# A change to a kernel

A Trainium2 kernel in raw Bass for eight cores. Each change is traced through the code before it is run; then its result is given, and at the end why.

## The inputs

From the reference program:

~~~python
D_MODEL = 1024
BATCH = 8
SEQ = 8192
DEPTH = 2
DEC_BATCH = 32
DEC_SEQ = 64
PAST_LEN = 4096
CHUNK = 64
MLP_CHUNK = 128
HEAD_DIM = 64
D_A = 512
N_HEADS_A = D_A // HEAD_DIM
D_B = 256
POOL_WINDOWS = (2, 4, 8, 16)
N_POOL_GROUPS = len(POOL_WINDOWS)
POOL_GROUP_DIM = D_B // N_POOL_GROUPS
POOL_STATE = max(POOL_WINDOWS) - 1
D_C = 256
N_HEADS_C = D_C // HEAD_DIM
CONV_W = 3
D_MIX = D_A + D_B + D_C
D_IN = 2 * D_A + D_B + 3 * D_C
D_FF = -(-8 * D_MODEL // (3 * 256)) * 256
ALPHA = (2 * DEPTH) ** 0.25
BETA = (8 * DEPTH) ** -0.25
LN_EPS = 1e-5
kernel_name = 'hybrid_stream_gmlp_pool_shortconv_step'
def setup_inputs(seed: int = 0) -> dict:
    key = jax.random.key(seed)
    ks = jax.random.split(key, 24)
    f32 = jnp.float32
    nrm = lambda k, shp, sc: jax.random.normal(k, shp, f32) * sc
    return {
        'x_prompt': nrm(ks[0], (BATCH, SEQ, D_MODEL), 1.0),
        'x_sample': nrm(ks[1], (DEC_BATCH, DEC_SEQ, D_MODEL), 1.0),
        'state_pool': nrm(ks[2], (DEPTH, DEC_BATCH, POOL_STATE, D_B), 1.0),
        'state_conv': nrm(ks[3], (DEPTH, DEC_BATCH, CONV_W - 1, D_C), 1.0),
        'ln_mix_g': 1.0 + nrm(ks[4], (DEPTH, D_MODEL), 0.02),
        'ln_mix_b': nrm(ks[5], (DEPTH, D_MODEL), 0.02),
        'w_in': nrm(ks[6], (DEPTH, D_MODEL, D_IN), D_MODEL ** -0.5),
        'v_norm_g': 1.0 + nrm(ks[7], (DEPTH, D_A), 0.02),
        'v_norm_b': nrm(ks[8], (DEPTH, D_A), 0.02),
        'w_spatial': nrm(ks[9], (DEPTH, N_HEADS_A, MLP_CHUNK, MLP_CHUNK), MLP_CHUNK ** -0.5),
        'b_spatial': 1.0 + nrm(ks[10], (DEPTH, N_HEADS_A, MLP_CHUNK), 0.02),
        'w_pool': nrm(ks[11], (DEPTH, N_POOL_GROUPS, POOL_GROUP_DIM, POOL_GROUP_DIM), POOL_GROUP_DIM ** -0.5),
        'pool_scale': 1.0 + nrm(ks[12], (DEPTH, D_B), 0.1),
        'conv_w': nrm(ks[13], (DEPTH, CONV_W, D_C), CONV_W ** -0.5),
        'w_out': nrm(ks[14], (DEPTH, D_MIX, D_MODEL), BETA * D_MIX ** -0.5),
        'ln_ffn_g': 1.0 + nrm(ks[15], (DEPTH, D_MODEL), 0.02),
        'ln_ffn_b': nrm(ks[16], (DEPTH, D_MODEL), 0.02),
        'w_gate': nrm(ks[17], (DEPTH, D_MODEL, D_FF), D_MODEL ** -0.5),
        'w_up': nrm(ks[18], (DEPTH, D_MODEL, D_FF), D_MODEL ** -0.5),
        'w_down': nrm(ks[19], (DEPTH, D_FF, D_MODEL), BETA * D_FF ** -0.5),
    }
~~~

## The kernel

This version passes the check below. Parts that the changes do not touch are left out, as marked.

~~~python
import contextlib
import numpy as np
import concourse.bass as bass
import concourse.mybir as mybir
from concourse.bass_utils import run_bass_kernel_spmd
F32 = mybir.dt.float32
F16 = mybir.dt.float16
AF = mybir.ActivationFunctionType
ALU = mybir.AluOpType
D = 1024
DFF = 2816
NFC = 22
# ... lines 13 to 16 left out
LEAD = 4
# ... lines 18 to 22 left out
    def __init__(self, sem, step=1):
        self.sem = sem
# ... lines 25 to 27 left out
    def up(self, key):
        self.n += self.step
        self.table[key] = self.n
        return self.step
# ... lines 32 to 37 left out
    def wait_ge(self, sig, key):
        v = sig.at(key)
        if self.seen.get(sig, 0) < v:
            self.seen[sig] = v
            self.eng.wait_ge(sig.sem, v)
# ... lines 43 to 47 left out
class Banks:
# ... lines 49 to 52 left out
    def take(self, gate, key, sig, sigkey, bank=None):
        b = self.n % 8 if bank is None else bank
        self.n = b + 1
        if self.gone[b] is not None:
            gate.wait_ge(*self.gone[b])
        self.gone[b] = (sig, sigkey)
        self.where[key] = b
        return b
# ... lines 61 to 68 left out
def make_blocks():
    blocks = []
    for bi in range(NB):
        subs = []
# ... lines 73 to 81 left out
def unit_tables():
    first = [("V", 0), ("V", 1)] + [("F", n) for n in ("xb", "gc", "h", "u01", "u23", "gb")] + [("O", j) for j in range(4)]
# ... lines 84 to 94 left out
def build():
# ... lines 96 to 105 left out
    ln_mix_g = din("ln_mix_g", [2, D]); ln_mix_b = din("ln_mix_b", [2, D])
# ... lines 107 to 138 left out
    wpbd = sb("wpbd", [128, 4, 128], F16)
    bmat = sb("bmat", [128, 8, 128], F32)
    idf = sb("idf", [128, 128], F32)
    idb = sb("idb", [128, 128], F16)
    cst_sb = sb("cst_sb", [128, 34], F32)
# ... lines 144 to 153 left out
    ps = nc.alloc_psum_tensor("ps", [128, 8, 512], F32)
    vng, vnb = vgb[:, 0, :], vgb[:, 1, :]
    g16, b16 = vgb[:, 0, :].bitcast(F16), vgb[:, 1, :].bitcast(F16)
# ... lines 157 to 161 left out
    xbuf = carve(0, 1056).rearrange("p (j t) -> p j t", j=2)
    pscr = carve(1056, 1056).rearrange("p (j t) -> p j t", j=2)
    zbuf = carve(2112, 1032).rearrange("p (j t) -> p j t", j=2)
    ybuf = carve(3144, 1024).rearrange("p (j t) -> p j t", j=2)
    ctmp = carve(4168, 1024).rearrange("p (j t) -> p j t", j=2)
    diff = hid[:, SC0 + 2 * 5192:SC0 + 2 * 5704].rearrange("p (j t) -> p j t", j=2)
    sttm = carve(5704, 256)
    sttm2 = carve(5960, 256)
    tl = carve(6216, 136).rearrange("p (j t) -> p j t", j=2)
# ... lines 171 to 208 left out
        si, c = (2, cc - 8) if cc >= 8 else divmod(cc, 4)
# ... lines 210 to 229 left out
    for bi in range(NB):
        for l, st in ((0, "in"), (0, "mix"), (0, "ffn"), (1, "mix")):
# ... lines 232 to 235 left out
    tiles0 = [(j, sub["si"], fh) for j in range(NJ) for sub in blocks[0] for fh in range(2)]
    with contextlib.ExitStack() as es:
# ... lines 238 to 240 left out
        pool_mm, state_mm, tail_mm, ws_mm, w_free = [sig(n) for n in ("pool_mm", "state_mm", "tail_mm", "ws_mm", "w_free")]
        ffn_cast, xb_head, xb_copy, z_head, z_copy = [sig(n) for n in ("ffn_cast", "xb_head", "xb_copy", "z_head", "z_copy")]
        conv_sc, pool_out, silu_out, sq_out, var_out, tail_copy, tail_out = [
            sig(n) for n in ("conv_sc", "pool_out", "silu_out", "sq_out", "var_out", "tail_copy", "tail_out")]
        set_act, ws_copy, vn_copy, ctail_ok, ptail_ok, c1_ok, xhat_ok = [
            sig(n) for n in ("set_act", "ws_copy", "vn_copy", "ctail_ok", "ptail_ok", "c1_ok", "xhat_ok")]
        v_stat, v_mean, v_cent, v_norm, z_mul = [sig(n) for n in ("v_stat", "v_mean", "v_cent", "v_norm", "z_mul")]
        psum_dve, diff_ok, conv_add_dve, z_bias, cat_u, cat_b, hid_ok = [
# ... lines 249 to 252 left out
        v_eps, v_rs, l_rs, l_nmr, res_g, res_mix, psum_pool, conv_add_pool = [
# ... lines 254 to 261 left out
        vnp_in, lnp_in, id_in, st_in, st2_in, cst_in, wsA_in, wsB_in, wp_in, gb16_in, stage_out = [
# ... lines 263 to 290 left out
        def unit_cast_job(m):
# ... lines 292 to 296 left out
            if k[0] == "F":
                c0 = {"xb": 1024, "gc": 1536, "h": 1792, "u01": 0, "u23": 256, "gb": 1280}[k[1]]
# ... lines 299 to 313 left out
        def seg(ap2d, nseg):
            return ap2d.rearrange("p (s q) -> p s q", s=nseg)
        class Geo:
            def __init__(self, sub):
                self.sample = sub["kind"] == "s"
                self.nch, self.c0, self.si = sub["nch"], sub["c0"], sub["si"]
                self.T, self.t0 = sub["nch"] * 128, sub["c0"] * 128
                self.nseg, self.seglen = (4, 64) if self.sample else (1, 512)
                self.var = 1 if self.sample else 0
                self.LP, self.LC = self.nseg * (15 + self.seglen), self.nseg * (2 + self.seglen)
                self.tails = self.sample or sub["last"]
                self.first = sub["first"]
            def xb_seg(self, j):
                return seg(xbuf[:, j, 0:self.LP], self.nseg)
            def z_seg(self, j):
                return seg(zbuf[:, j, 0:self.LC], self.nseg)
            def xb_valid(self, j):
                return self.xb_seg(j)[:, :, 15:]
            def z_valid(self, j, off=2):
                return self.z_seg(j)[:, :, off:off + self.seglen]
        def subkeys(bi, l, si):
            if si > 0:
                return bi, l, si - 1
            p = 2 * bi + l
            if p == 0:
                return None
            pb, pl = divmod(p - 1, 2)
            return pb, pl, len(blocks[pb]) - 1
        def gu_end(bi, l):
            return (bi, l, NJ - 1, 2, 1, 1) if bi == 0 else (bi, l, NJ - 1, "P4", 1)
        def pe_program(pe, banks):
# ... lines 345 to 349 left out
            def f_group(bi, l, G, name, j, un, freer):
                wu = unit(2 * bi + l, ("F", un)).rearrange("p (k n) -> p k n", k=8)
                key = (bi, l, G.si, name, j)
                b = banks.take(g, key, freer, key)
                jj = j % 2
                for kc in range(7):
# ... lines 356 to 361 stand in the diff
                    for l in range(2):
                        b = banks.take(g, ("ws", var, l), ws_copy, (var, l))
                        for h in range(7):
                            pe.transpose(out=psb(b)[:, h, :], in_=src_h[:, l * 8 + h, :], identity=idb[:])
                        pe.transpose(out=psb(b)[:, 7, :], in_=src_h[:, l * 8 + 7, :], identity=idb[:]).then_inc(ws_mm.sem, ws_mm.up((var, l)))
            def product(key, b, wt, mov, opens):
                for kc in range(4):
                    mm = pe.matmul(ps[:, b, :], lhsT=wt[:, kc, :], rhs=mov[:, kc, :], start=(opens and kc == 0), stop=(kc == 3),
                                   skip_group_check=True)
                mm.then_inc(g_mm.sem, g_mm.up(key))
            def first_products(bi, l, j, pair):
                wl = unit(2 * bi + l, ("L", j)).rearrange("p (w k n) -> p w k n", w=2, k=8)
                K = (bi, l, j)
                for w in range(2):
                    b = banks.take(g, ("A",) + K + (w,), hid_ok if w else silu_out, K + ("11",), bank=pair + w)
                    product(K + ("P1", w), b, wl[:, w, 0:4, :], A11, True)
            def second_products(bi, l, j):
                wl = unit(2 * bi + l, ("L", j)).rearrange("p (w k n) -> p w k n", w=2, k=8)
                K = (bi, l, j)
                for w in range(2):
                    g.wait_ge(c1_ok, K + (w,))
                    product(K + ("P2", w), banks.of(("A",) + K + (w,)), wl[:, w, 4:8, :], A12, False)
# ... lines 384 to 409 left out
            g.wait_ge(set_act, "idb")
            for bi in range(NB):
                subs = blocks[bi]
                chs = chunks_of(bi)
                for l in range(2):
                    p = 2 * bi + l
                    for sub in subs:
                        G = Geo(sub)
                        for c in range(G.nch):
                            cc = G.c0 + c
                            w0 = unit(p, ("V", 0)).rearrange("p (k n) -> p k n", k=4)
                            w1 = unit(p, ("V", 1)).rearrange("p (k n) -> p k n", k=4)
                            n = in_use(bi, l, cc)
                            g.wait_ge(xt_in[n % 4], n)
                            b = banks.take(g, ("v", bi, l, cc), v_cent, (bi, l, cc))
                            xc = xT_chunk(cc)
# ... lines 426 to 431 stand in the diff
                            f_group(bi, l, G, "gc", j, "gc", z_copy)
                        if G.sample:
                            g.wait_ge(st_in, l)
                            g.wait_ge(st2_in, l)
                            for j in range(2):
                                b = banks.take(g, ("sp", l, j), xb_head, (bi, l, G.si, j))
                                pe.matmul(ps[:, b, 0:60], lhsT=stin[0:60, 0, j * 128:(j + 1) * 128], rhs=idf[0:60, 0:60],
                                          start=True, stop=True).then_inc(state_mm.sem, state_mm.up((l, 0, j)))
                                b = banks.take(g, ("sc", l, j), z_head, (bi, l, G.si, j))
                                pe.matmul(ps[:, b, 0:8], lhsT=stin[0:8, 1, j * 128:(j + 1) * 128], rhs=idf[0:8, 0:8],
                                          start=True, stop=True).then_inc(state_mm.sem, state_mm.up((l, 1, j)))
                        for j in range(2):
# ... lines 444 to 456 stand in the diff
                            g.wait_ge(vn_copy, (bi, l, G.c0 + G.nch - 1))
                        else:
                            g.wait_ge(v_norm, (bi, l, G.c0 + G.nch - 1))
                        for j in range(4):
                            b = banks.take(g, ("z", bi, l, G.si, j), z_bias, (bi, l, G.si, j))
                            for c in range(G.nch):
                                for hh in range(2):
                                    h = 2 * j + hh
                                    sx = (l * 2 + G.var) * 8 + h
                                    mm = pe.matmul(ps[hh * 64:(hh + 1) * 64, b, c * 128:(c + 1) * 128],
                                                   lhsT=vn(G.c0 + c)[:, h * 64:(h + 1) * 64], rhs=wsT[:, sx, :], start=True, stop=True)
                                    if c == G.nch - 1 and hh == 1:
# ... lines 469 to 479 stand in the diff
                        g.wait_ge(cat_u, (bi, l, sub["si"], "u", 3))
                        g.wait_ge(cat_b, (bi, l, sub["si"], "gb", 1))
                        g.wait_ge(pool_out, (bi, l, sub["si"], 1))
                        for k in range(8):
                            wk = unit(p, ("O", k // 2)).rearrange("p (k n) -> p k n", k=2)[:, k % 2, :]
                            for hf in range(2):
                                mm = pe.matmul(ps[:, b + hf, :], lhsT=cat(k, cc * 128, (cc + 1) * 128), rhs=wk[:, hf * 512:(hf + 1) * 512],
                                               start=(k == 0), stop=(k == 7))
                            if k == 7:
# ... lines 489 to 494 stand in the diff
                                G = Geo(sub)
                                if j == 0:
                                    for c in range(G.nch):
                                        n = xb_use[bi, l, "mix", G.c0 + c]
                                        g.wait_ge(xt_in[n % 4], n)
                                for fh in range(2):
                                    for w in range(2):
                                        wr = unit(p, ("R", j, w)).rearrange("p (h k n) -> p h k n", h=2, k=8)
                                        key = (bi, l, j, G.si, fh, w)
                                        b = banks.take(g, ("g", key), hid_ok if w else silu_out, (bi, l, j, G.si, fh))
                                        for kc in range(8):
                                            mm = pe.matmul(ps[:, b, 0:G.T], lhsT=wr[:, fh, kc, :], rhs=xh(G.si)[:, kc, :],
                                                           start=(kc == 0), stop=(kc == 7))
                                        mm.then_inc(g_mm.sem, g_mm.up(key))
                    else:
# ... lines 510 to 513 left out
                        for j in range(LEAD):
                            first_products(bi, l, j, pairs[j])
                        for j in range(LEAD):
# ... lines 517 to 521 left out
                    for i, (sub, c, cc) in enumerate(chs):
                        b = banks.take_two(g, ("d", bi, l, cc), res_add, (bi, l, 1, cc))
                        for k in range(NFC):
# ... lines 525 to 535 left out
                            elif k % 2 == 1 and i == len(chs) - 1:
                                mm.then_inc(w_free.sem, w_free.up(unit_no(p, ("D", k // 2))))
        def act_program(act, banks):
# ... lines 539 to 544 left out
            def variance(bi, l, part, cc):
                N = (bi, l, part, cc)
                g.wait_ge(sq_out, N)
                act.activation(out=lvar[:, cc:cc + 1], in_=lsq[:, cc:cc + 1], func=AF.Identity, bias=epst[:, 0:1],
                               scale=1.0 / D).then_inc(var_out.sem, var_out.up(N))
# ... lines 550 to 559 left out
            def c1_copy(bi, l, j, w):
# ... lines 561 to 565 left out
                act.copy(out=c1buf(j, w), in_=ps[:, banks.of(("A",) + K + (w,)), :]).then_inc(c1_ok.sem, c1_ok.up(K + (w,)))
            def silu11(bi, l, j):
# ... lines 568 to 571 left out
                act.activation(out=s11buf[j % 2], in_=ps[:, banks.of(("A",) + K + (0,)), :], func=AF.Silu).then_inc(silu_out.sem, silu_out.up(K + ("11",)))
# ... lines 573 to 580 left out
            for bi in range(NB):
                subs = blocks[bi]
                chs = chunks_of(bi)
                n_ch = len(chs)
                for l in range(2):
                    for sub in subs:
# ... lines 587 to 614 left out
                                xb_copy.sem, xb_copy.up(S + ("xb", j)))
# ... lines 616 to 642 left out
                            act.copy(out=wpbd[:], in_=stP).then_inc(set_act.sem, set_act.up("wpbd"))
# ... lines 644 to 655 left out
                        for j in range(2):
                            act.activation(out=seg(ybuf[:, j, 0:G.T], G.nseg), in_=G.z_valid(j, 0), func=AF.Copy,
                                           scale=cw[:, l, j, 0:1]).then_inc(conv_sc.sem, conv_sc.up(S + (j, 0)))
                            for k in (1, 2):
                                if j == 1:
                                    g.wait_ge(cadd, S + (0, k))
                                act.activation(out=seg(ctmp[:, k - 1, 0:G.T], G.nseg), in_=G.z_valid(j, k), func=AF.Copy,
                                               scale=cw[:, l, j, k:k + 1]).then_inc(conv_sc.sem, conv_sc.up(S + (j, k)))
                        if G.tails:
                            for j in range(2):
                                act.copy(out=seg(tl[:, j, 0:15 * G.nseg], G.nseg), in_=G.xb_seg(j)[:, :, G.seglen:G.seglen + 15])
                                act.copy(out=seg(tl[:, j, 60:60 + 2 * G.nseg], G.nseg),
                                         in_=G.z_seg(j)[:, :, G.seglen:G.seglen + 2]).then_inc(tail_copy.sem, tail_copy.up(S + (j,)))
                            for o, m, dst in ((0, 15 * G.nseg, sttm), (60, 2 * G.nseg, sttm2)):
                                g.wait_ge(tail_mm, S + (o,))
                                act.copy(out=dst[0:m, :], in_=ps[0:m, banks.of(("tail",) + S + (o,)), 0:256]).then_inc(
                                    tail_out.sem, tail_out.up(S + (o,)))
                        for j in range(2):
                            g.wait_ge(pool_mm, S + (j,))
                            act.activation(out=cat(4 + j, G.t0, G.t0 + G.T), in_=ps[:, banks.of(("pm",) + S + (j,)), 0:G.T], func=AF.Identity,
                                           scale=pscale[:, l, j:j + 1]).then_inc(pool_out.sem, pool_out.up(S + (j,)))
# ... lines 677 to 718 left out
                    for i, (sub, c, cc) in enumerate(chs):
                        if l == 0 and i >= 1:
                            cast(bi, l, chs[i - 1][2])
                        square(bi, l, 1, cc)
                        variance(bi, l, 1, cc)
        def dve_program(dve, banks):
            g = Gate(dve)
            rw = cst_sb[:, 0:2]
            msk = cst_sb[:, 2:4]
            dve.memset(mhalf[:], -0.5)
            dve.memset(epst[:], EPS)
            dve.memset(ptail[:], 0.0)
# ... lines 731 to 737 stand in the diff
                if bi == 0 and l == 0 and G.si == 0:
                    g.wait_ge(cst_in, "all")
                if G.sample:
                    g.wait_ge(xb_head, S + (1,))
                    g.wait_ge(v_out, l)
# ... lines 743 to 784 stand in the diff
                g.wait_ge(d_mm if part else o_mm, (bi, l, cc))
                if part:
                    g.wait_ge(res_mix, (bi, l, cc))
                elif l == 0:
# ... lines 789 to 792 left out
                dve.scalar_tensor_tensor(out=xres[:, cc, :], in0=xres[:, cc, :], scalar=ALPHA, in1=ps[:, b:b + 2, :].rearrange("p a b -> p (a b)"),
                                         op0=ALU.mult, op1=ALU.add, accum_out=lsum[:, cc:cc + 1]).then_inc(res_add.sem, res_add.up(N))
                g.wait_ge(res_add, N)
                dve.tensor_scalar_mul(out=lneg[:, cc:cc + 1], in0=lsum[:, cc:cc + 1], scalar1=-1.0 / D).then_inc(res_neg.sem, res_neg.up(N))
            def mix_norm(bi, l, cc):
                n = xb_use[bi, l, "mix", cc]
                xn = xbf[:, n % 4, :]
                g.wait_ge(l_rs, (bi, l, 0, cc))
                g.wait_ge(xt_in[n % 4], n - 4)
                if cc == 0:
                    g.wait_ge(gb16_in, 2 * bi + l)
                    if bi == 0:
                        g.wait_ge(state_mm, (l, 1, 1))
                dve.tensor_scalar(out=xn, in0=xres[:, cc, :], scalar1=lneg[:, cc:cc + 1], scalar2=lrs[:, cc:cc + 1],
                                  op0=ALU.add, op1=ALU.mult).then_inc(nrm_step.sem, nrm_step.up((n, 0)))
                g.wait_ge(nrm_step, (n, 0))
                dve.tensor_tensor(out=xn, in0=xn, in1=g16, op=ALU.mult).then_inc(nrm_step.sem, nrm_step.up((n, 1)))
                g.wait_ge(nrm_step, (n, 1))
                dve.tensor_tensor(out=xn, in0=xn, in1=b16, op=ALU.add).then_inc(mix_cast.sem, mix_cast.up(n))
            def x_sums(bi, l, c):
                K = (bi, l, c)
                for q in (c, c + 4):
                    n = xb_use[bi, l, "mix", q]
                    g.wait_ge(xt_in[n % 4], n)
                cs = slice(c * 128, (c + 1) * 128)
                dve.tensor_tensor(out=S3[:, :, cs], in0=A11[:, :, cs], in1=S1[:, :, cs], op=ALU.subtract).then_inc(x_sum.sem, x_sum.up(K + (0,)))
                g.wait_ge(x_sum, K + (0,))
                dve.tensor_tensor(out=S1[:, :, cs], in0=S1[:, :, cs], in1=A22[:, :, cs], op=ALU.add).then_inc(x_sum.sem, x_sum.up(K + (1,)))
                g.wait_ge(x_sum, K + (1,))
                dve.tensor_tensor(out=S2[:, :, cs], in0=S1[:, :, cs], in1=A11[:, :, cs], op=ALU.subtract).then_inc(x_sum.sem, x_sum.up(K + (2,)))
                g.wait_ge(x_sum, K + (2,))
                dve.tensor_tensor(out=S4[:, :, cs], in0=A12[:, :, cs], in1=S2[:, :, cs], op=ALU.subtract).then_inc(x_sum.sem, x_sum.up(K + (3,)))
            def weight_sums(l, j):
# ... lines 826 to 828 left out
                for w in range(2):
# ... lines 830 to 834 left out
                    dve.tensor_tensor(out=t1, in0=b12, in1=b11, op=ALU.subtract).then_inc(t_sum.sem, t_sum.up((l, j, w, 1)))
                    dve.tensor_tensor(out=t3, in0=b22, in1=b12, op=ALU.subtract).then_inc(t_sum.sem, t_sum.up((l, j, w, 3)))
                    g.wait_ge(t_sum, (l, j, w, 1))
                    dve.tensor_tensor(out=t2, in0=b22, in1=t1, op=ALU.subtract).then_inc(t_sum.sem, t_sum.up((l, j, w, 2)))
                    g.wait_ge(t_sum, (l, j, w, 2))
                    dve.tensor_tensor(out=t4, in0=b21, in1=t2, op=ALU.subtract).then_inc(t_sum.sem, t_sum.up((l, j, w, 4)))
            def hid11(bi, l, j):
                K = (bi, l, j)
                g.wait_ge(silu_out, K + ("11",))
                g.wait_ge(g_mm, K + ("P2", 1))
                dve.tensor_tensor(out=hidv(bi, j, 0, 512), in0=s11buf[j % 2], in1=ps[:, banks.of(("A",) + K + (1,)), :], op=ALU.mult).then_inc(
                    hid_ok.sem, hid_ok.up(K + ("11",)))
            def rest(bi, l, j):
                K = (bi, l, j)
                def add_x0(w):
# ... lines 850 to 854 left out
                    dve.tensor_tensor(out=x0buf(w), in0=ps[:, banks.of(("B",) + K + (w,)), :], in1=c1buf(j, w), op=ALU.add).then_inc(x0_ok.sem, x0_ok.up(K + (w,)))
                def add_x1(w):
                    g.wait_ge(g_mm, K + ("P5", w))
                    g.wait_ge(x0_ok, K + (w,))
                    dve.tensor_tensor(out=c1buf(j, w), in0=ps[:, banks.of(("B",) + K + (w,)), :], in1=c1buf(j, w), op=ALU.add).then_inc(x1_ok.sem, x1_ok.up(K + (w,)))
                def add_22(w):
# ... lines 861 to 865 left out
                    dve.tensor_tensor(out=up_buf["22"] if w else c22g, in0=ps[:, banks.of(("D",) + K + (w,)), :], in1=c1buf(j, w), op=ALU.add).then_inc(
                        c22_ok.sem, c22_ok.up(K + (w,)))
                def add_12(w):
# ... lines 869 to 872 left out
                    dve.tensor_tensor(out=up_buf["12"] if w else c1buf(j, 0), in0=ps[:, banks.of(("C",) + K + (w,)), :], in1=c1buf(j, w), op=ALU.add).then_inc(
                        c12_ok.sem, c12_ok.up(K + (w,)))
                def add_21(w):
# ... lines 876 to 878 left out
                    dve.tensor_tensor(out=up_buf["21"] if w else x0buf(0), in0=ps[:, banks.of(("D",) + K + (w,)), :], in1=x0buf(w), op=ALU.add).then_inc(
                        c21_ok.sem, c21_ok.up(K + (w,)))
                def gated(q, okay):
# ... lines 882 to 885 left out
                    dve.tensor_tensor(out=hidv(bi, f, t0, t0 + 512), in0=silu_buf[q], in1=up_buf[q], op=ALU.mult).then_inc(
# ... lines 887 to 902 left out
            for bi in range(NB):
                subs = blocks[bi]
                chs = chunks_of(bi)
                for l in range(2):
                    for sub in subs:
# ... lines 908 to 911 left out
                        for c in range(0, G.nch, 2):
                            for q in (c, c + 1):
                                K = (bi, l, G.c0 + q)
                                g.wait_ge(v_mm, K)
                                dve.bn_stats(out=vst[:, q % 2, :], in_=ps[:, banks.of(("v",) + K), :]).then_inc(v_stat.sem, v_stat.up(K))
                                g.wait_ge(v_stat, K)
                                dve.bn_aggr(out=vmv[:, G.c0 + q, :], in_=vst[:, q % 2, :]).then_inc(v_mean.sem, v_mean.up(K))
                            for q in (c, c + 1):
                                K = (bi, l, G.c0 + q)
# ... lines 921 to 927 left out
                                dve.scalar_tensor_tensor(out=sscr[:, q % 2, :], in0=ps[:, banks.of(("v",) + K), :], scalar=vmv[:, G.c0 + q, 0:1],
                                                         in1=vng, op0=ALU.subtract, op1=ALU.mult).then_inc(v_cent.sem, v_cent.up(K))
                            for q in (c, c + 1):
                                cc = G.c0 + q
                                K = (bi, l, cc)
                                g.wait_ge(v_cent, K)
                                g.wait_ge(v_rs, (bi, l, G.c0 + c + 1))
                                if G.si == 0 and c == 0 and not (bi == 0 and l == 0):
                                    pb, pl = divmod(2 * bi + l - 1, 2)
                                    g.wait_ge(d_mm, (pb, pl, chunks_of(pb)[-1][2]))
                                dst = vout[:, q, :] if G.sample else vn(cc)
                                dve.scalar_tensor_tensor(out=dst, in0=sscr[:, q % 2, :], scalar=vrs[:, cc:cc + 1], in1=vnb,
# ... lines 940 to 945 stand in the diff
                            g.wait_ge(z_copy, S + ("gc", j))
                            dve.tensor_tensor(out=G.z_valid(j), in0=G.z_valid(j), in1=seg(ps[:, banks.of(zk), 0:G.T], G.nseg),
                                              op=ALU.mult).then_inc(z_mul.sem, z_mul.up(zk))
                        if bi == 0 and l == 0 and G.si == 0:
# ... lines 950 to 965 stand in the diff
                            wb = G.seglen if G.sample else 128
                            g.wait_ge(z_mm, S + (j,))
                            if j >= 2:
                                g.wait_ge(cat_u, S + ("u", j - 2))
                            else:
                                g.wait_ge(v_norm, (bi, l, G.c0 + G.nch - 1))
                            dve.tensor_tensor(out=sscr[:, j % 2, 0:G.T].rearrange("p (c i) -> p c i", c=nb),
                                              in0=ps[:, banks.of(("z",) + S + (j,)), 0:G.T].rearrange("p (c i) -> p c i", c=nb),
                                              in1=bmat[:, bx:bx + 1, 0:wb].broadcast_to([128, nb, wb]), op=ALU.add).then_inc(z_bias.sem, z_bias.up(S + (j,)))
                            uk = S + ("u", j)
                            g.wait_ge(z_bias, S + (j,))
# ... lines 977 to 982 stand in the diff
                            g.wait_ge(conv_add_dve if bi == 0 else conv_add_pool, S + (j, 2))
                            dve.tensor_tensor(out=cat(6 + j, G.t0, G.t0 + G.T), in0=ybuf[:, j, 0:G.T], in1=ps[:, banks.of(bk), 0:G.T],
                                              op=ALU.mult).then_inc(cat_b.sem, cat_b.up(bk))
                    for i, (sub, c, cc) in enumerate(chs):
                        residual(bi, l, 0, cc)
                        if i >= 1:
                            mix_norm(bi, l, chs[i - 1][2])
                        if bi > 0 and i == 7:
                            x_sums(bi, l, 0)
                    if bi == 0:
                        mix_norm(bi, l, chs[-1][2])
                        g.wait_ge(tails_out, (bi, l, 2, 1))
                        for i, (j, si, fh) in enumerate(tiles0):
                            G = Geo(subs[si])
                            if si == 0 and fh == 0:
                                weight_sums(l, j)
                            key = (bi, l, j, si, fh)
                            g.wait_ge(silu_out, key)
                            g.wait_ge(g_mm, key + (1,))
# ... lines 1002 to 1015 stand in the diff
                        for j in range(NJ):
                            rest(bi, l, j)
                    for i, (sub, c, cc) in enumerate(chs):
# ... lines 1019 to 1024 left out
                        dve.scalar_tensor_tensor(out=xres[:, cc, :], in0=xres[:, cc, :], scalar=lneg[:, cc:cc + 1], in1=lng[:],
                                                 op0=ALU.add, op1=ALU.mult).then_inc(res_cent.sem, res_cent.up(N))
                        g.wait_ge(res_cent, N)
                        g.wait_ge(l_rs, N)
                        dve.scalar_tensor_tensor(out=xres[:, cc, :], in0=xres[:, cc, :], scalar=lrs[:, cc:cc + 1], in1=lnbt[:],
                                                 op0=ALU.mult, op1=ALU.add).then_inc(res_done.sem, res_done.up(N))
        def pool_program(pool, banks):
# ... lines 1032 to 1058 left out
            def mix_rows(bi, l, cc):
                K = (bi, l, cc)
                g.wait_ge(xhat_ok, K)
                pool.tensor_tensor(out=xres[:, cc, :], in0=xres[:, cc, :], in1=lng[:], op=ALU.mult).then_inc(res_g.sem, res_g.up(K))
                g.wait_ge(res_g, K)
                pool.tensor_tensor(out=xres[:, cc, :], in0=xres[:, cc, :], in1=lnbt[:], op=ALU.add).then_inc(res_mix.sem, res_mix.up(K))
# ... lines 1065 to 1071 left out
            g.wait_ge(set_dve, "tails")
            for bi in range(NB):
                subs = blocks[bi]
                chs = chunks_of(bi)
                n_ch = len(chs)
                for l in range(2):
                    p = 2 * bi + l
# ... lines 1079 to 1084 stand in the diff
                        endsub = sub is subs[-1]
                        before = subkeys(bi, l, G.si)
                        for c in range(0, G.nch, 2):
                            cc = G.c0 + c + 1
# ... lines 1089 to 1094 left out
                            pool.tensor_scalar(out=vrs[:, cc - 1:cc + 1], in0=vmv[:, cc - 1:cc + 1, 1], scalar1=1.0, scalar2=EPS,
                                               op0=ALU.mult, op1=ALU.add).then_inc(v_eps.sem, v_eps.up(K))
                            root(v_rs, K, vrs[:, cc - 1:cc + 1], vrs[:, cc - 1:cc + 1], v_eps, 2)
                        if G.sample:
# ... lines 1099 to 1109 stand in the diff
                            g.wait_ge(set_act, "wpbd")
                            for q in range(5, n_ch):
                                load_rows(0, q)
                        if bi > 0:
                            LP = G.LP
                            A, B = pscr[:, 0, :], pscr[:, 1, :]
                            g.wait_ge(xb_head, S)
                            g.wait_ge(xb_copy, S + ("xb", 0))
                            if before is not None:
                                g.wait_ge(diff_ok, before + (1,))
                            X = xbuf[:, 0, :]
                            pool.tensor_tensor(out=A[:, 1:LP], in0=X[:, 1:LP], in1=X[:, 0:LP - 1], op=ALU.add).then_inc(
                                psum_pool.sem, psum_pool.up(S + (0, 2)))
                            X = xbuf[:, 1, :]
                            g.wait_ge(xb_copy, S + ("xb", 1))
                            g.wait_ge(diff_ok, S + (0,))
                            pool.tensor_tensor(out=A[:, 1:LP], in0=X[:, 1:LP], in1=X[:, 0:LP - 1], op=ALU.add).then_inc(
                                psum_pool.sem, psum_pool.up(S + (1, 2)))
                            g.wait_ge(psum_pool, S + (1, 2))
                            pool.tensor_tensor(out=B[:, 3:LP], in0=A[:, 3:LP], in1=A[:, 1:LP - 2], op=ALU.add).then_inc(
                                psum_pool.sem, psum_pool.up(S + (1, 4)))
# ... lines 1131 to 1136 stand in the diff
                                    if k == 2:
                                        g.wait_ge(conv_add_pool, S + (j, 1))
                                    yv = ybuf[:, j, 0:G.T]
                                    pool.tensor_tensor(out=yv, in0=yv, in1=ctmp[:, k - 1, 0:G.T], op=ALU.add).then_inc(
                                        conv_add_pool.sem, conv_add_pool.up(S + (j, k)))
                        if endsub:
                            for k in (("F", "u01"), ("F", "u23"), ("F", "gb")):
                                freed(k)
                    for i, (sub, c, cc) in enumerate(chs):
# ... lines 1146 to 1150 left out
                        pool.tensor_tensor(out=lnmr[:, cc:cc + 1], in0=lneg[:, cc:cc + 1], in1=lrs[:, cc:cc + 1], op=ALU.mult).then_inc(
                            l_nmr.sem, l_nmr.up((bi, l, cc)))
                    g.wait_ge(lnp_in, (bi, l, 0))
                    if bi == 0:
                        for j in range(NJ):
                            if j >= 1 and j <= n_ch:
                                mix_rows(bi, l, chs[j - 1][2])
# ... lines 1158 to 1180 left out
        def sp_program(sp, banks):
            g = Gate(sp)
            lnsrc = {0: (ln_mix_g, ln_mix_b), 1: (ln_ffn_g, ln_ffn_b)}
            def load_vn(p):
# ... lines 1185 to 1191 left out
                sp.dma_start(out=vng, in_=v_norm_g[l:l + 1, :].broadcast_to([128, 512])).then_inc(vnp_in.sem, vnp_in.up((p, 0)))
                sp.dma_start(out=vnb, in_=v_norm_b[l:l + 1, :].broadcast_to([128, 512])).then_inc(vnp_in.sem, vnp_in.up(p))
            def load_ln(bi, l, part):
# ... lines 1195 to 1200 left out
                sp.dma_start(out=lng[:], in_=gs[l:l + 1, :].broadcast_to([128, D])).then_inc(lnp_in.sem, lnp_in.up((bi, l, part, 0)))
                sp.dma_start(out=lnbt[:], in_=bs[l:l + 1, :].broadcast_to([128, D])).then_inc(lnp_in.sem, lnp_in.up((bi, l, part)))
# ... lines 1203 to 1218 left out
                sp.dma_start(out=wst[l, pos_s["A", j]], in_=stage[:, 0:2048]).then_inc(stage_out.sem, stage_out.up((l, j, 0)))
                sp.dma_start(out=wst[l, pos_s["B", j]][:, 0:1024], in_=stage[:, 2048:3072]).then_inc(stage_out.sem, stage_out.up((l, j, 1)))
# ... lines 1221 to 1261 left out
            sp.dma_start(out=stA, in_=w_spatial.rearrange("l h i j -> i (l h) j")).then_inc(wsA_in.sem, wsA_in.up("A"))
# ... lines 1263 to 1282 left out
            for bi in range(NB):
                subs = blocks[bi]
                chs = chunks_of(bi)
# ... lines 1286 to 1361 left out
        banks = Banks()
# ... lines 1363 to 1389 left out
    up = (p >= 64)
# ... lines 1391 to 1425 left out
    return tuple(np.ascontiguousarray(a.astype(np.float32)) for a in (y_p, y_s, pp, pss, cp, cs, vs))
# ... lines 1427 to 1431 left out
~~~

## The check

Each version is built for the chip and then run in the instruction-level simulator with its race detector on. The run must end, and the outputs must be finite and agree with the reference within bounds. A version can fail by a data race, a semaphore race, a deadlock, NaN or inf, wrong values, a read of memory that it has not written, or a refusal by the build. The simulator fills memory that was never written with NaN and refuses most reads of bytes that still belong to an earlier tile.

## Change 1, to the kernel above

~~~diff
--- before.py
+++ after.py
@@ -356,6 +356,19 @@
                     pe.matmul(ps[:, b, 0:G.T], lhsT=wu[:, kc, jj * 128:(jj + 1) * 128], rhs=xh(G.si)[:, kc, :], start=(kc == 0), stop=False)
                 pe.matmul(ps[:, b, 0:G.T], lhsT=wu[:, 7, jj * 128:(jj + 1) * 128], rhs=xh(G.si)[:, 7, :],
                           start=False, stop=True).then_inc(f_mm.sem, f_mm.up(key))
+            def pooled(bi, l, G):
+                if G.tails:
+                    g.wait_ge(tail_copy, (bi, l, G.si, 1))
+                    for o, m in ((0, 15 * G.nseg), (60, 2 * G.nseg)):
+                        b = banks.take(g, ("tail", bi, l, G.si, o), tail_out, (bi, l, G.si, o))
+                        pe.matmul(ps[0:m, b, 0:128], lhsT=tl[:, 0, o:o + m], rhs=idf[:, :], start=True, stop=True)
+                        pe.matmul(ps[0:m, b, 128:256], lhsT=tl[:, 1, o:o + m], rhs=idf[:, :],
+                                  start=True, stop=True).then_inc(tail_mm.sem, tail_mm.up((bi, l, G.si, o)))
+                for j in range(2):
+                    b = banks.take(g, ("pm", bi, l, G.si, j), pool_out, (bi, l, G.si, j))
+                    g.wait_ge(diff_ok, (bi, l, G.si, j))
+                    pe.matmul(ps[:, b, 0:G.T], lhsT=wpbd[:, l * 2 + j, :], rhs=diff[:, j, 0:G.T],
+                              start=True, stop=True).then_inc(pool_mm.sem, pool_mm.up((bi, l, G.si, j)))
             def spatial_setup():
                 g.wait_ge(set_act, "cats")
                 for var, src_h in ((0, catA), (1, catB)):
@@ -426,6 +439,8 @@
                             for kc in range(7):
                                 pe.matmul(ps[:, b, :], lhsT=xc[:, kc, :], rhs=(w0 if kc < 4 else w1)[:, kc % 4, :], start=(kc == 0), stop=False)
                             pe.matmul(ps[:, b, :], lhsT=xc[:, 7, :], rhs=w1[:, 3, :], start=False, stop=True).then_inc(v_mm.sem, v_mm.up((bi, l, cc)))
+                        if G.si > 0:
+                            pooled(bi, l, Geo(subs[G.si - 1]))
                         for j in range(2):
                             f_group(bi, l, G, "xb", j, "xb", xb_copy)
                         for j in range(2):
@@ -444,13 +459,6 @@
                             f_group(bi, l, G, "h", j, "h", z_mul)
                         if bi == 0 and l == 0 and G.si == 0:
                             spatial_setup()
-                        if G.tails:
-                            g.wait_ge(tail_copy, (bi, l, G.si, 1))
-                            for o, m in ((0, 15 * G.nseg), (60, 2 * G.nseg)):
-                                b = banks.take(g, ("tail", bi, l, G.si, o), tail_out, (bi, l, G.si, o))
-                                pe.matmul(ps[0:m, b, 0:128], lhsT=tl[:, 0, o:o + m], rhs=idf[:, :], start=True, stop=True)
-                                pe.matmul(ps[0:m, b, 128:256], lhsT=tl[:, 1, o:o + m], rhs=idf[:, :],
-                                          start=True, stop=True).then_inc(tail_mm.sem, tail_mm.up((bi, l, G.si, o)))
                         if bi == 0 and l == 0 and G.si == 0:
                             g.wait_ge(set_dve, "mask")
                         if G.sample:
@@ -469,11 +477,6 @@
                                         mm.then_inc(z_mm.sem, z_mm.up((bi, l, G.si, j)))
                             f_group(bi, l, G, "u", j, "u01" if j < 2 else "u23", cat_u)
                         for j in range(2):
-                            b = banks.take(g, ("pm", bi, l, G.si, j), pool_out, (bi, l, G.si, j))
-                            g.wait_ge(diff_ok, (bi, l, G.si, j))
-                            pe.matmul(ps[:, b, 0:G.T], lhsT=wpbd[:, l * 2 + j, :], rhs=diff[:, j, 0:G.T],
-                                      start=True, stop=True).then_inc(pool_mm.sem, pool_mm.up((bi, l, G.si, j)))
-                        for j in range(2):
                             f_group(bi, l, G, "gb", j, "gb", cat_b)
                     for i, (sub, c, cc) in enumerate(chs):
                         b = banks.take_two(g, ("o", bi, l, cc), res_add, (bi, l, 0, cc))
@@ -489,6 +492,8 @@
                                 mm.then_inc(o_mm.sem, o_mm.up((bi, l, cc)))
                             elif k % 2 == 1 and i == len(chs) - 1:
                                 mm.then_inc(w_free.sem, w_free.up(unit_no(p, ("O", k // 2))))
+                        if i == 0:
+                            pooled(bi, l, Geo(subs[-1]))
                     if bi == 0:
                         for j in range(NJ):
                             for sub in subs:
@@ -731,7 +736,7 @@
             dve.memset(ctail[:], 0.0).then_inc(set_dve.sem, set_dve.up("tails"))
             dve.memset(stB, 0.0)
             dve.memset(stP, 0.0).then_inc(set_dve.sem, set_dve.up("zeros"))
-            def pool_sums(bi, l, G):
+            def pool_sums(bi, l, G, j):
                 S = (bi, l, G.si)
                 LP = G.LP
                 A, B = pscr[:, 0, :], pscr[:, 1, :]
@@ -743,42 +748,41 @@
                     g.wait_ge(vn_copy, (bi, l, G.c0 + G.nch - 1))
                 else:
                     g.wait_ge(xb_head, S)
-                for j in range(2):
-                    X = xbuf[:, j, :]
-                    g.wait_ge(xb_copy, S + ("xb", j))
-                    if bi == 0:
-                        dve.tensor_tensor(out=A[:, 1:LP], in0=X[:, 1:LP], in1=X[:, 0:LP - 1], op=ALU.add).then_inc(psum_dve.sem, psum_dve.up(S + (j, 2)))
-                        g.wait_ge(psum_dve, S + (j, 2))
-                        if j == 1:
-                            dve.tensor_tensor(out=B[:, 3:LP], in0=A[:, 3:LP], in1=A[:, 1:LP - 2], op=ALU.add).then_inc(
-                                psum_dve.sem, psum_dve.up(S + (j, 4)))
-                            g.wait_ge(psum_dve, S + (j, 4))
-                            dve.tensor_tensor(out=A[:, 7:LP], in0=B[:, 7:LP], in1=B[:, 3:LP - 4], op=ALU.add).then_inc(
-                                psum_dve.sem, psum_dve.up(S + (j, 8)))
-                            g.wait_ge(psum_dve, S + (j, 8))
-                    else:
-                        g.wait_ge(psum_pool, S + (j, 8 if j else 2))
-                    if j == 0:
-                        dve.scalar_tensor_tensor(out=B[:, 3:LP], in0=A[:, 1:LP - 2], scalar=msk[:, 0:1], in1=A[:, 3:LP],
-                                                 op0=ALU.mult, op1=ALU.add).then_inc(psum_dve.sem, psum_dve.up(S + (j, "w")))
-                    else:
-                        dve.scalar_tensor_tensor(out=B[:, 15:LP], in0=A[:, 7:LP - 8], scalar=msk[:, 1:2], in1=A[:, 15:LP],
-                                                 op0=ALU.mult, op1=ALU.add).then_inc(psum_dve.sem, psum_dve.up(S + (j, "w")))
-                    g.wait_ge(psum_dve, S + (j, "w"))
-                    if subkeys(bi, l, G.si) is not None:
-                        g.wait_ge(pool_mm, subkeys(bi, l, G.si) + (j,))
-                    Bv = seg(B[:, 0:LP], G.nseg)[:, :, 15:]
-                    st = dve.scalar_tensor_tensor(out=seg(diff[:, j, 0:G.T], G.nseg), in0=Bv, scalar=rw[:, j:j + 1], in1=G.xb_valid(j),
-                                                  op0=ALU.mult, op1=ALU.subtract)
-                    if G.first:
-                        st.then_inc(psum_dve.sem, psum_dve.up(S + (j, "d")))
-                        rc = cst_sb[:, 4 + 15 * j:4 + 15 * (j + 1)]
-                        dve.tensor_tensor(out=A[:, 0:15], in0=B[:, 15:30], in1=rc, op=ALU.mult).then_inc(psum_dve.sem, psum_dve.up(S + (j, "f")))
-                        g.wait_ge(psum_dve, S + (j, "f"))
-                        st = dve.tensor_tensor(out=diff[:, j, 0:15], in0=A[:, 0:15], in1=X[:, 15:30], op=ALU.subtract)
-                    st.then_inc(diff_ok.sem, diff_ok.up(S + (j,)))
-                    if bi == 0:
-                        g.wait_ge(diff_ok, S + (j,))
+                X = xbuf[:, j, :]
+                g.wait_ge(xb_copy, S + ("xb", j))
+                if bi == 0:
+                    dve.tensor_tensor(out=A[:, 1:LP], in0=X[:, 1:LP], in1=X[:, 0:LP - 1], op=ALU.add).then_inc(psum_dve.sem, psum_dve.up(S + (j, 2)))
+                    g.wait_ge(psum_dve, S + (j, 2))
+                    if j == 1:
+                        dve.tensor_tensor(out=B[:, 3:LP], in0=A[:, 3:LP], in1=A[:, 1:LP - 2], op=ALU.add).then_inc(
+                            psum_dve.sem, psum_dve.up(S + (j, 4)))
+                        g.wait_ge(psum_dve, S + (j, 4))
+                        dve.tensor_tensor(out=A[:, 7:LP], in0=B[:, 7:LP], in1=B[:, 3:LP - 4], op=ALU.add).then_inc(
+                            psum_dve.sem, psum_dve.up(S + (j, 8)))
+                        g.wait_ge(psum_dve, S + (j, 8))
+                else:
+                    g.wait_ge(psum_pool, S + (j, 8 if j else 2))
+                if j == 0:
+                    dve.scalar_tensor_tensor(out=B[:, 3:LP], in0=A[:, 1:LP - 2], scalar=msk[:, 0:1], in1=A[:, 3:LP],
+                                             op0=ALU.mult, op1=ALU.add).then_inc(psum_dve.sem, psum_dve.up(S + (j, "w")))
+                else:
+                    dve.scalar_tensor_tensor(out=B[:, 15:LP], in0=A[:, 7:LP - 8], scalar=msk[:, 1:2], in1=A[:, 15:LP],
+                                             op0=ALU.mult, op1=ALU.add).then_inc(psum_dve.sem, psum_dve.up(S + (j, "w")))
+                g.wait_ge(psum_dve, S + (j, "w"))
+                if subkeys(bi, l, G.si) is not None:
+                    g.wait_ge(pool_mm, subkeys(bi, l, G.si) + (j,))
+                Bv = seg(B[:, 0:LP], G.nseg)[:, :, 15:]
+                st = dve.scalar_tensor_tensor(out=seg(diff[:, j, 0:G.T], G.nseg), in0=Bv, scalar=rw[:, j:j + 1], in1=G.xb_valid(j),
+                                              op0=ALU.mult, op1=ALU.subtract)
+                if G.first:
+                    st.then_inc(psum_dve.sem, psum_dve.up(S + (j, "d")))
+                    rc = cst_sb[:, 4 + 15 * j:4 + 15 * (j + 1)]
+                    dve.tensor_tensor(out=A[:, 0:15], in0=B[:, 15:30], in1=rc, op=ALU.mult).then_inc(psum_dve.sem, psum_dve.up(S + (j, "f")))
+                    g.wait_ge(psum_dve, S + (j, "f"))
+                    st = dve.tensor_tensor(out=diff[:, j, 0:15], in0=A[:, 0:15], in1=X[:, 15:30], op=ALU.subtract)
+                st.then_inc(diff_ok.sem, diff_ok.up(S + (j,)))
+                if bi == 0:
+                    g.wait_ge(diff_ok, S + (j,))
             def residual(bi, l, part, cc):
                 N = (bi, l, part, cc)
                 b = banks.of(("d" if part else "o", bi, l, cc))
@@ -940,6 +944,7 @@
                                                          op0=ALU.mult, op1=ALU.add).then_inc(v_norm.sem, v_norm.up(K))
                         if G.sample:
                             g.wait_ge(v_norm, (bi, l, G.c0 + G.nch - 1))
+                        pool_sums(bi, l, G, 0)
                         for j in range(2):
                             zk = S + ("h", j)
                             g.wait_ge(f_mm, zk)
@@ -950,16 +955,7 @@
                             for sl in range(2):
                                 g.wait_ge(ws_copy, (0, sl))
                                 dve.memset(wsT[64:128, sl * 16:sl * 16 + 8, 0:64], 0.0).then_inc(set_dve.sem, set_dve.up("mask" if sl else "mask0"))
-                        pool_sums(bi, l, G)
-                        if bi == 0:
-                            for j in range(2):
-                                for k in (1, 2):
-                                    g.wait_ge(conv_sc, S + (j, k))
-                                    yv = seg(ybuf[:, j, 0:G.T], G.nseg)
-                                    if k == 2:
-                                        g.wait_ge(conv_add_dve, S + (j, 1))
-                                    dve.tensor_tensor(out=yv, in0=yv, in1=seg(ctmp[:, k - 1, 0:G.T], G.nseg), op=ALU.add).then_inc(
-                                        conv_add_dve.sem, conv_add_dve.up(S + (j, k)))
+                        pool_sums(bi, l, G, 1)
                         for j in range(4):
                             bx = l * 4 + j
                             nb = G.T // G.seglen if G.sample else G.nch
@@ -977,6 +973,15 @@
                             g.wait_ge(f_mm, uk)
                             dve.tensor_tensor(out=cat(j, G.t0, G.t0 + G.T), in0=sscr[:, j % 2, 0:G.T], in1=ps[:, banks.of(uk), 0:G.T],
                                               op=ALU.mult).then_inc(cat_u.sem, cat_u.up(uk))
+                        if bi == 0:
+                            for j in range(2):
+                                for k in (1, 2):
+                                    g.wait_ge(conv_sc, S + (j, k))
+                                    yv = seg(ybuf[:, j, 0:G.T], G.nseg)
+                                    if k == 2:
+                                        g.wait_ge(conv_add_dve, S + (j, 1))
+                                    dve.tensor_tensor(out=yv, in0=yv, in1=seg(ctmp[:, k - 1, 0:G.T], G.nseg), op=ALU.add).then_inc(
+                                        conv_add_dve.sem, conv_add_dve.up(S + (j, k)))
                         for j in range(2):
                             bk = S + ("gb", j)
                             g.wait_ge(f_mm, bk)
@@ -1002,14 +1007,13 @@
                             dve.tensor_tensor(out=hidv(bi, j + NJ * fh, G.t0, G.t0 + G.T), in0=sscr[:, i % 2, 0:G.T],
                                               in1=ps[:, banks.of(("g", key + (1,))), 0:G.T], op=ALU.mult).then_inc(hid_ok.sem, hid_ok.up(key))
                     else:
+                        x_sums(bi, l, 1)
+                        mix_norm(bi, l, 7)
+                        x_sums(bi, l, 2)
                         hid11(bi, l, 0)
-                        mix_norm(bi, l, 7)
-                        x_sums(bi, l, 1)
-                        hid11(bi, l, 1)
-                        x_sums(bi, l, 2)
                         x_sums(bi, l, 3)
-                        hid11(bi, l, 2)
-                        hid11(bi, l, 3)
+                        for j in range(1, LEAD):
+                            hid11(bi, l, j)
                         g.wait_ge(mix_cast, xb_use[bi, l, "mix", 7])
                         if subs[-1]["last"]:
                             g.wait_ge(tails_out, (bi, l, 1, 1))
@@ -1079,6 +1083,10 @@
                     def freed(k):
                         if bi == 0:
                             cast_unit(unit_no(p, k) + NSLOT)
+                    def load_gb16():
+                        g.wait_ge(v_norm, (bi, l, chs[-1][2]))
+                        pool.dma_start(out=g16, in_=ln_mix_g[l:l + 1, :].broadcast_to([128, D])).then_inc(gb16_in.sem, gb16_in.up((p, 0)))
+                        pool.dma_start(out=b16, in_=ln_mix_b[l:l + 1, :].broadcast_to([128, D])).then_inc(gb16_in.sem, gb16_in.up(p))
                     for sub in subs:
                         G = Geo(sub)
                         S = (bi, l, G.si)
@@ -1099,11 +1107,10 @@
                             g.wait_ge(v_norm, (bi, l, G.c0 + G.nch - 1))
                             pool.dma_start(out=o_v[l].rearrange("(c p) d -> p c d", p=128), in_=vout).then_inc(v_out.sem, v_out.up(l))
                         if endsub:
-                            g.wait_ge(v_norm, (bi, l, G.c0 + G.nch - 1))
-                            pool.dma_start(out=g16, in_=ln_mix_g[l:l + 1, :].broadcast_to([128, D])).then_inc(gb16_in.sem, gb16_in.up((p, 0)))
-                            pool.dma_start(out=b16, in_=ln_mix_b[l:l + 1, :].broadcast_to([128, D])).then_inc(gb16_in.sem, gb16_in.up(p))
                             for k in (("V", 0), ("V", 1), ("F", "xb"), ("F", "gc"), ("F", "h")):
                                 freed(k)
+                            if bi == 0:
+                                load_gb16()
                         if bi == 0 and l == 0 and G.si == 0:
                             for q in range(5):
                                 load_rows(0, q)
@@ -1131,6 +1138,8 @@
                             g.wait_ge(psum_pool, S + (1, 4))
                             pool.tensor_tensor(out=A[:, 7:LP], in0=B[:, 7:LP], in1=B[:, 3:LP - 4], op=ALU.add).then_inc(
                                 psum_pool.sem, psum_pool.up(S + (1, 8)))
+                            if endsub:
+                                load_gb16()
                             for j in range(2):
                                 for k in (1, 2):
                                     g.wait_ge(conv_sc, S + (j, k))
~~~

### Trace

1. Hunks in order.
 - PE: new `pooled(bi, l, G)` holds the tail matmuls (`tl`, `idf`, `tail_mm`) and the `pm` matmuls (`wpbd`, `diff`, `pool_mm`).
 - PE: after the v groups of a sub with `G.si > 0`, `pooled` runs for the sub before.
 - PE: the tail block after `spatial_setup` and the `pm` loop before `gb` go.
 - PE: after the first `o` chunk, `pooled` runs for the last sub.
 - DVE: `pool_sums` takes `j`; j=0 goes before `z_mul`, j=1 stays after it. The bi=0 conv adds move behind the `cat_u` loop.
 - DVE, bi>0: `x_sums(1)` moves before `mix_norm(7)`, `x_sums(2)` and `x_sums(3)` come sooner, and `hid11` 1 to 3 come last.
 - Pool: the `g16`/`b16` DMAs become `load_gb16`, after `freed` for bi=0 and after the window sums for bi>0.

2. Coverage. With three subs (si 0, 1, 2), `pooled` runs for 0 inside sub 1, for 1 inside sub 2, and for 2 after `o` chunk 0. With two subs it runs for 0 inside sub 1 and for 1 after chunk 0. Each sub gets it once, in the old key order, so `pool_mm` and `tail_mm` keep a monotone table. With one sub, `o` chunk 0 would wait on `pool_out` of a sub whose `pm` matmul comes later. `si, c = (2, cc - 8) if cc >= 8 else divmod(cc, 4)` gives at least two subs once there are eight chunks, and `i == 7` for bi>0 shows eight. Chunk 0 is in sub 0, whose `pooled` is already issued.

3. Can ACT hold up PE? ACT ends sub s waiting for `tail_mm` and `pool_mm` of s. PE reaches those after v of s+1. PE takes in sub s end z0 u0 z1 u1 z2 u2 z3 u3 gb0 gb1. The next takes look eight back: v0 at z1, v1 at u1, v2 at z2, v3 at u2, pm0 at z3, pm1 at u3. Their freers are `z_bias` and `cat_u`, both DVE. None needs `pool_out` of s. The v groups also wait for `xt_in`; the lines producing input chunks are left out. The printed ffn casts come after layer 0's subs and ahead of layer 1's, so no visible ACT work behind `pool_out(s)` feeds them.

4. Sample sub: v0, v1, pm0, pm1, xb0, xb1, gc0, gc1 fill eight banks. The four state groups then reuse the banks of v0, v1 (`v_cent`) and pm0, pm1 (`pool_out` of sub 1). ACT issues those `pool_out` copies before sub 2's heads, so `xb_head` is not needed first. h0 and h1 reuse xb0 and xb1, freed by `xb_copy`. If tails exist, two more takes come before xb; only the sample or the last sub has tails, and those are `pooled` after chunk 0.

5. After `o` chunk 0: its pair of banks and the two or, with tails, four of `pooled` replace z and u banks, freed by DVE. `cat_b` waits for the conv adds, which need `conv_sc`. ACT issues `conv_sc` before its tail and pool waits. From PE, chunk 0's residual needs only `o_mm`. Later chunks of the last sub wait for `pool_out`, which now comes after chunk 0 on PE. The chain ends.

6. Conv adds behind `cat_u`. ACT at j=1 does `g.wait_ge(cadd, S + (0, k))`, so it stops until DVE finishes four `cat_u`. These need `z_mm` and u groups, whose banks reach back to gc (`z_copy`), h (`z_mul`) and, in the first sub, the ws banks (`ws_copy`). PE no longer waits for `tail_copy` in front of z. That removed wait matters: with it, `tail_copy` behind `conv_sc` j=1 would close a cycle through the moved adds. It now stands in `pooled`, after u and gb are issued. The cycle is open.

7. `pool_sums(0)` before `z_mul`. It waits for `xb_copy` 0, and for `pool_mm` of the sub before. PE issues that `pool_mm` before this sub's xb groups. In bi>0 it waits for `psum_pool` (0, 2), which Pool issues after `xb_copy` and `diff_ok` of the earlier sub; Pool's preceding conv adds wait for the earlier sub's `conv_sc`, which reads the product of that sub's `z_mul`. No cycle.
 For the sample it also waits for `v_out` and `vn_copy`. `v_out` follows `v_norm`, issued above it. `vn_copy` is an ACT copy whose place is left out; if ACT waited for `z_mul` ahead of it, the wait would be circular. The printed lines do not show such an order.

8. Scratch `pscr`: does j=1 overwrite what j=0 reads? For bi=0, `g.wait_ge(diff_ok, S + (j,))` ends j=0. For bi>0, Pool writes A for j=1 after `g.wait_ge(diff_ok, S + (0,))`, and B after that. The `z_mul` ops in between touch `zbuf` only. Closed.

9. `diff` lives longer. The next write waits for `pool_mm` at the same `j` of `subkeys`, so PE has read it. `diff`, `tl` and `pscr` lie in `hid`. FFN writes come after all residuals; the last `o_mm` waits for `pool_out` of the last sub, hence for `pool_mm`. The output of tails keeps its `tails_out` waits.

10. `ctmp` and `ybuf` across subs: ACT rewrites them in s+1. DVE issues `z_mul` of s+1 after `cat_b` of s, and `cat_b` waits for conv adds on both paths. The visible `conv_sc` reads `zbuf`, a product of `z_mul`, though its wait is in left-out lines. The relative order is the same as before at a sub boundary.

11. `wpbd` and `idf` have no printed wait in `pooled`. Every PE wait that preceded the old `pm` (`ws_copy` through bank reuse, `mask`, `diff_ok`) still precedes the new one, which is only later in the stream. For tails, `tail_copy` remains.

12. `cat(4 + j)` of the last sub is written while later `o` chunks may run. Chunks of the subs before it read columns below its `t0`; the last sub writes columns from its `t0`, at least 512, and its own chunks wait for `pool_out`. Disjoint.

13. `load_gb16` overwrites `vng`/`vnb`. It waits for `v_norm` of `chs[-1]`, the same chunk as before, and the last reads of both operands precede that. For bi=0 it follows casts for V and F units, which depend on PE through h; h needs no `gb16_in`. For bi>0 it follows sums that need `xb_copy` and `diff_ok` j=0 only. The f32 to f16 cast stays on the GpSimd queue, where the Trainium skill places casting DMAs.

14. `x_sums(1)` reads chunks 1 and 5. `mix_norm(5)` ran at i=6, and the sums wait for `xt_in` of both. `x_sums(2)` needs 2 and 6; 6 ran at i=7. `x_sums(3)` needs 7, after `mix_norm(7)`. Could it spoil P1/P2 inputs? The printed ops name S1 to S4 as outputs and A11, A12, A22 as inputs; `x_sums(0)` already ran ahead of any `hid11`. P2 is not shown waiting for `x_sum`, and `hid11` still runs 0, 1, 2, 3, so s11buf frees in order.

15. Weighing. No printed line gives a race or a cycle. The riskiest new access is PE's delayed read of `diff`, closed by `g.wait_ge(pool_mm, subkeys(bi, l, G.si) + (j,))`. The remaining doubt is a hang through the unseen place of `vn_copy`, and after it the left-out input casts. The forecast is a pass.

Verdict before the run: it passes the check (chance of passing: 75 in 100).

### Result

The version failed with a data race.

~~~text
RaceCondition: Single-core race (core 0)
READ(wpbd) without proper synchronization with prior op WRITE(wpbd) which is Activation instruction #15, but this READ is only synchronized with Activation instructions through #14.
Prior Instruction I-29025 : ACT TensorCopy out=[dt.float16@wpbd_set:[[512, 128], [1, 512]]] in=[dt.float32@xres_set+5120:[[10240, 128], [1, 512]]]  update:S[set_act]++1
Current Instruction I-312 :  PE Matmult out=[dt.float32@ps_set+2048:[[4096, 128], [1, 512]]] in=[dt.float16@hid_set+25744:[[28160, 128], [1, 512]], dt.float16@wpbd_set:[[512, 128], [1, 128]]] start_tensor_calc=True stop_tensor_calc=True tile_size=(128, 128) tile_position=(0, 0)  update:S[pool_mm]++1
~~~

## Trying a fix

The first `pm` matmul (I-312, `pool_mm`) reads `wpbd`, written by ACT #15, I-29025, which raises `set_act`; PE is covered only through #14. Nothing in `pooled` waits for key "wpbd". In the old order `pm` 0 took the bank of z0, eight takes back. Its freer `z_bias` 0 followed the conv adds on DVE, and these wait for `conv_sc`, issued by ACT after `wpbd`. The hunk moving the conv adds behind `cat_u` took that cover away: `pm` 0 now reuses z3, and neither `z_bias` nor `diff_ok` follows `conv_sc`. Step 11 counted `ws_copy`, `mask` and `diff_ok` only. PE must wait for `set_act` "wpbd" itself. Inside `pooled` one wait serves both call sites, and the conv adds keep their new place.

~~~diff
--- before.py
+++ after.py
@@ -367,4 +367,5 @@
                 for j in range(2):
                     b = banks.take(g, ("pm", bi, l, G.si, j), pool_out, (bi, l, G.si, j))
+                    g.wait_ge(set_act, "wpbd")
                     g.wait_ge(diff_ok, (bi, l, G.si, j))
                     pe.matmul(ps[:, b, 0:G.T], lhsT=wpbd[:, l * 2 + j, :], rhs=diff[:, j, 0:G.T],
~~~

The wait names the very increment of the write, so the read is ordered for every sub. ACT issues `wpbd` before `conv_sc` of the first sub, and the first `pm` comes only in the next sub, so no cycle shows. After the first time `seen` drops the wait. The remaining risk is another cover that the moved conv adds gave, or the left-out place of `vn_copy` in the sample sub. These weigh less than the cured fault. Chance of passing: 82 in 100.

The patched version passed the check.

The pass confirms that the missing order on `wpbd` was the only fault this check finds; the patched version was not run on a chip. The wait cures the fault: it names the copy's own signal and executes once, since `seen` drops later ones. It gives up no part of the change, only PE's freedom to reach the first `pm` matmul before the copy. Just ahead of `pooled`'s `pm` loop would serve as well.

## Why change 1 failed

A cross-engine read needs a chain of waits from the write, because the engines run independently, as the Trainium skill's architecture page states. Before the change that chain was indirect: bank reuse, then DVE's program order, then `conv_sc`, with ScalarE's strict FIFO behind it. The condition around the `wpbd` copy is in left-out lines; that the copy runs ahead of the first sub's `conv_sc` rests on its printed place and on its number, #15, in the message. Nothing orders the pair on a chip either, so PE could read there what `wpbd` held before the copy; not run.

The trace in hindsight. Step 11 visited the place and closed it wrongly. It assumed that a wait which stays in the PE stream still guarantees the same things, and traced none of the waits it listed to the "wpbd" signal. What a bank wait implies comes from the freeing engine's program order, which the same diff altered.

Step 6 examined that very move, but only for a cycle. Step 3 had already counted that pm0 takes z3's bank and pm1 u3's, freed by `z_bias` and `cat_u`; that recount holds. Placing those signals before the moved conv adds would have shown that the bank wait no longer carried the copy to PE. Step 15's "No printed line gives a race" falls with step 11. Two lists were also too short, without bearing on this fault. Step 6 leaves out that in a four-chunk sub with `G.si > 0`, z0 and u0 reuse the `pm` banks, freed by `pool_out`, and z1 and u1 the xb banks, freed by `xb_copy`. Step 13's "only" leaves out the printed waits for `xb_head` and for `diff_ok` at j=1 of the sub before. The feared hang did not occur in the patched version.

To carry over. When a block with waits is moved on one engine, list which older writes its later signals carried to other engines, and check each once-written operand such as `wpbd` for a surviving chain, especially where the only guard was a bank-reuse wait.
